# A change to a kernel

A Trainium2 kernel in raw Bass. Each change is traced through the code before it is run; then its result is given, and at the end why.

## The inputs

From the reference program:

~~~python
D_MODEL = 1024
BATCH = 1
SEQ = 256
DEPTH = 1
MIX_WIDTH = D_MODEL
HEAD_DIM = 64
ATTN_WIDTH = MIX_WIDTH // 2
N_ATTN_HEADS = ATTN_WIDTH // HEAD_DIM
CONV_WIDTH = MIX_WIDTH - ATTN_WIDTH
CONV_GROUPS = 8
CONV_KERNEL = 31
MOBA_BLOCK = 256
MOBA_TOPK = 3
Q_CHUNK = 32
N_BUCKETS = 32
MAX_DISTANCE = 1024
FFN_HIDDEN = 2816
FFN_CONV = 3
EPS = 1e-6
NEG = -1e30
kernel_name = "hymba_moba_conformer_convffn_adaln"
_drawn_inputs = setup_inputs
def setup_inputs(seed: int = 0) -> dict:
    key = jax.random.key(seed)
    ks = jax.random.split(key, 20)
    D, F = D_MODEL, FFN_HIDDEN
    n_in = 3 * ATTN_WIDTH + 2 * CONV_WIDTH
    nrm = jax.random.normal
    f32 = jnp.float32
    return {
        "x": nrm(ks[0], (BATCH, SEQ, D), f32),
        "c": nrm(ks[1], (BATCH, D), f32),
        "rel_bias": 0.5 * nrm(ks[2], (N_ATTN_HEADS, N_BUCKETS), f32),
        "ada_w": 0.5 * D ** -0.5 * nrm(ks[3], (DEPTH, D, 6 * D), f32),
        "ada_b": 0.02 * nrm(ks[4], (DEPTH, 6 * D), f32),
        "norm1_g": 1.0 + 0.05 * nrm(ks[5], (DEPTH, D), f32),
        "w_in": D ** -0.5 * nrm(ks[6], (DEPTH, D, n_in), f32),
        "q_norm_g": 1.0 + 0.05 * nrm(ks[7], (DEPTH, HEAD_DIM), f32),
        "k_norm_g": 1.0 + 0.05 * nrm(ks[8], (DEPTH, HEAD_DIM), f32),
        "conv_dw_w": CONV_KERNEL ** -0.5 * nrm(ks[9], (DEPTH, CONV_KERNEL, CONV_WIDTH), f32),
        "conv_dw_b": 0.02 * nrm(ks[10], (DEPTH, CONV_WIDTH), f32),
        "conv_norm_g": 1.0 + 0.05 * nrm(ks[11], (DEPTH, CONV_WIDTH), f32),
        "conv_norm_b": 0.02 * nrm(ks[12], (DEPTH, CONV_WIDTH), f32),
        "w_out": MIX_WIDTH ** -0.5 * nrm(ks[13], (DEPTH, MIX_WIDTH, D), f32),
        "norm2_g": 1.0 + 0.05 * nrm(ks[14], (DEPTH, D), f32),
        "w_up": D ** -0.5 * nrm(ks[15], (DEPTH, D, 2 * F), f32),
        "ffn_dw_w": FFN_CONV ** -0.5 * nrm(ks[16], (DEPTH, FFN_CONV, 2 * F), f32),
        "ffn_dw_b": 0.02 * nrm(ks[17], (DEPTH, 2 * F), f32),
        "w_down": F ** -0.5 * nrm(ks[18], (DEPTH, F, D), f32),
    }
def setup_inputs(seed=0):
    import zlib
    import numpy as np
    out = dict(_drawn_inputs(seed))
    spreads = {}
    factors = {'rel_bias': 2.933,
     'ada_b': 2.775,
     'norm1_g': 6.585,
     'q_norm_g': 8.0,
     'k_norm_g': 8.0,
     'conv_dw_b': 8.0,
     'conv_norm_g': 7.189,
     'conv_norm_b': 29.733,
     'norm2_g': 3.757,
     'ffn_dw_b': 8.0}
    for name, (base, spread) in spreads.items():
        noise = np.random.default_rng([zlib.crc32(name.encode()), seed]).standard_normal(out[name].shape)
        drawn = base * np.exp(spread * noise) if base else spread * noise
        out[name] = __import__('jax').numpy.asarray(drawn.astype(out[name].dtype))
    for name, factor in factors.items():
        out[name] = (out[name] * factor).astype(out[name].dtype)
    return out
~~~

## The kernel

This version passes the check below. Parts that the changes do not touch are left out, as marked.

~~~python
import math
from contextlib import ExitStack
import numpy as np
import concourse.bass as bass
from concourse import mybir
D_MODEL, SEQ = 1024, 256
HEADS, HEAD_DIM = 8, 64
CONV_TAPS, FFN_TAPS = 31, 3
FFN_HIDDEN = 2816
N_BUCKETS, MAX_DISTANCE = 32, 1024
EPS, NEG = 1e-6, -1e30
P = 128
KT = D_MODEL // P
ST = SEQ // P
CT = D_MODEL // 2 // P
FT = FFN_HIDDEN // P
SLOT = 2048
ADA_GROUPS = [(0, 1, 2, 3), (4, 5, 10, 11), (6, 7, 8, 9)]
UP_DOWN = [("up", 0), ("up", 1)]
for _i in range(FT // 2):
# ... lines 21 to 28 stand in the diff
          ("ada", 3), ("ada", 4), ("ada", 5), ("ada", 6), ("ada", 7), ("conv", 2)]
_ada = KT
for _s in [("conv", j) for j in range(FIRST, CT)] + [("qk", j) for j in range(CT)] + [("v", 0), ("v", 1)]:
    if _s not in STREAM:
        STREAM.append(_s)
    for _ in range(ADA_AFTER.get(_s, 0)):
        STREAM.append(("ada", _ada))
# ... lines 36 to 42 stand in the diff
RAW, PARTS = 6, 3
PIECE = SLOT // 4
COLS = {}
_at = 0
for _name, _n in [("c", KT), ("norm1_g", KT), ("norm2_g", KT), ("sh1_b", KT), ("sc1_b", KT), ("sh2_b", KT),
                  ("sc2_b", KT), ("conv_w", CT * CONV_TAPS), ("conv_b", CT), ("gn_g", CT), ("gn_b", CT),
                  ("ffn_w", 2 * FT * FFN_TAPS), ("ffn_b", 2 * FT), ("q_g", 1), ("k_g", 1)]:
    COLS[_name] = (_at, _n)
    _at += _n
# ... lines 52 to 58 stand in the diff
    nf = np.maximum(d, 1).astype(np.float32)
    large = exact + (np.log(nf / np.float32(exact)) / np.float32(math.log(MAX_DISTANCE / exact))
# ... lines 61 to 63 left out
def hymba_layer(nc, stream, x_t, x_rows, cols_in, ada_b_gates, rel_bias, out):
# ... lines 65 to 68 left out
    with ctx:
        def sb(name, shape, dt=f32):
            return ctx.enter_context(nc.sbuf_tensor(name, shape, dt))
        def sem(name):
            return ctx.enter_context(nc.semaphore(name))
        bank = [ctx.enter_context(nc.psum_tensor(f"bank{i}", [P, 512], f32)) for i in range(8)]
# ... lines 75 to 78 left out
        xmod = sb("xmod", [P, KT, SEQ])
        act_hi = sb("act_hi", [P, KT, SEQ], f32r)
        act_lo = sb("act_lo", [P, KT, SEQ], f32r)
        xr = sb("xr", [P, ST, D_MODEL])
        gate = sb("gate", [P, 2, D_MODEL])
        cols = sb("cols", [P, N_COLS])
        silu_c = sb("silu_c", [P, KT])
        gates_b = sb("gates_b", [P, 512])
        mod_rows = sb("mod_rows", [P, 512])
        scale = sb("scale", [P, 2, KT])
# ... lines 89 to 91 left out
        ident = sb("ident", [P, P])
        ones = sb("ones", [P, P])
        half_mean = sb("half_mean", [P, P])
        to_group = sb("to_group", [P, 8, 16])
        from_group = sb("from_group", [16, 8, P])
        pick = sb("pick", [P, 1])
        table = sb("table", [HEADS, N_BUCKETS])
        bias_rows = sb("bias_rows", [HEADS, 384])
        bias = sb("bias", [P, HEADS, SEQ])
        glu_gate = sb("glu_gate", [P, 2, SEQ])
        glu = sb("glu", [P, CT, SEQ + CONV_TAPS - 1])
        conv = sb("conv", [P, CT, SEQ])
        gn_stat = sb("gn_stat", [P, ST * 8])
# ... lines 105 to 111 stand in the diff
        q_gain = sb("q_gain", [P, 1])
        v = gate[:, 1, :].rearrange("p (t n) -> p t n", t=ST)
        prob = sb("prob", [P, 3, 384])
        prob_t = sb("prob_t", [P, 2, 384])
        peak = sb("peak", [P, 2 * HEADS])
        npeak = sb("npeak", [P, 2 * HEADS])
        total = sb("total", [P, 2 * HEADS])
        rtotal = sb("rtotal", [P, 2 * HEADS])
# ... lines 120 to 134 left out
        cols_ready, xt_left, xt_right, xr_ready = (sem(s) for s in ("cols_ready", "xt_left", "xt_right", "xr_ready"))
        gates_b_ready, table_ready = sem("gates_b_ready"), sem("table_ready")
        rows_filled, rows_stored, bias_ready = sem("rows_filled"), sem("rows_stored"), sem("bias_ready")
        norm1_copied, norm1_turned, norm1_read, norm1_scale = (
            sem(s) for s in ("norm1_copied", "norm1_turned", "norm1_read", "norm1_scale"))
        pool_step, ones_ready, consts_ready = sem("pool_step"), sem("ones_ready"), sem("consts_ready")
        ada_used, w_used = sem("ada_used"), sem("w_used")
        hi_piece, lo_piece = sem("hi_piece"), sem("lo_piece")
# ... lines 143 to 149 stand in the diff
        sig_ready, glu_ready = sem("sig_ready"), sem("glu_ready")
        tap = sem("tap")
        qk_raw, qk_sq_ready, qk_ssq, qk_std, qk_inverted, qk_turned, qk_rs, qk_bc, qk_normed = (
            sem(s) for s in ("qk_raw", "qk_sq_ready", "qk_ssq", "qk_std", "qk_inverted", "qk_turned", "qk_rs", "qk_bc", "qk_normed"))
        v_ready, rinv_ready, xhat_ready, mixed = sem("v_ready"), sem("rinv_ready"), sem("xhat_ready"), sem("mixed")
        scores, biased, peaked, exped, inverted, normed, turned, turned_copied, attended, att_hi, att_lo = (
            sem(s) for s in ("scores", "biased", "peaked", "exped", "inverted", "normed", "turned", "turned_copied",
                             "attended", "att_hi", "att_lo"))
        gn_mean, gn_centred, gn_sq, gn_ssq, gn_std, gn_inverted, gn_turned, gn_rs, gn_bc, gn_scaled, gn_silu, mix_hi, mix_lo = (
            sem(s) for s in ("gn_mean", "gn_centred", "gn_sq", "gn_ssq", "gn_std", "gn_inverted", "gn_turned", "gn_rs", "gn_bc", "gn_scaled",
                             "gn_silu", "mix_hi", "mix_lo"))
# ... lines 161 to 165 left out
        out_part, out_ready, out_left, stored = sem("out_part"), sem("out_ready"), sem("out_left"), sem("stored")
        def col(name, i=0):
            a, _ = COLS[name]
# ... lines 169 to 172 left out
        def slot(kind, i):
            return raw[:, AT[kind, i] % RAW, :]
        def arrived(eng, kind, i):
            n = AT[kind, i]
            eng.wait_ge(raw_ready[n % RAW], 16 * (n // RAW + 1))
# ... lines 178 to 190 stand in the diff
            sp.dma_start(xt[:, 0:KT // 2, :], x_t[:, 0:KT // 2, :]).then_inc(xt_left, 16)
            sp.dma_start(xt[:, KT // 2:, :], x_t[:, KT // 2:, :]).then_inc(xt_right, 16)
            sp.dma_start(cols[:, :], cols_in).then_inc(cols_ready, 16)
            for n, (kind, i) in enumerate(STREAM):
                if n >= RAW:
                    k0, i0 = STREAM[n - RAW]
                    if k0 == "ada":
                        sp.wait_ge(ada_used, i0 + 1)
                    else:
                        sp.wait_ge(lo_done, SP_AT[k0, i0] + 1)
                sp.dma_start(raw[:, n % RAW, :], stream[n]).then_inc(raw_ready[n % RAW], 16)
                if (kind, i) == ("v", 1):
# ... lines 203 to 209 stand in the diff
            for i in range(2 * ST - 1):
                sp.wait_ge(out_ready, i + 1)
# ... lines 212 to 216 left out
        def _(pool):
# ... lines 218 to 252 left out
            for k in range(POOL_LOWS):
# ... lines 254 to 257 left out
                nc.gpsimd.tensor_tensor(act_lo[:, k, :], xmod[:, k, :], act_hi[:, k, :].bitcast(f32),
                                        ALU.subtract).then_inc(xn_lo_pool, 1)
            fill_rows(buckets[27:])
# ... lines 261 to 267 stand in the diff
            for t in range(ST):
                pool.wait_ge(x2_part, 2 * t + 1)
                nc.gpsimd.tensor_tensor(xr[:, t, 0:512], xr[:, t, 0:512], tmp[:, 2 * t, :], ALU.add).then_inc(x2_left, 1)
            for k in range(1, KT, 2):
                pool.wait_ge(xn2_hi, k + 1)
                nc.gpsimd.tensor_tensor(act_lo[:, k, :], xt[:, k, :], act_hi[:, k, :].bitcast(f32),
                                        ALU.subtract).then_inc(xn2_lo_pool, 1)
            pool.wait_ge(out_part, 2 * ST)
# ... lines 276 to 278 left out
        def _(act):
            def split_hi(m):
                if m >= len(SPLIT):
                    return
                arrived(act, *SPLIT[m])
                if m >= PARTS:
                    act.wait_ge(w_used, m - PARTS + 1)
                nc.scalar.activation(w_hi[:, m % PARTS, :], slot(*SPLIT[m]), ACT.Copy).then_inc(hi_done, 1)
# ... lines 287 to 326 left out
            def qk_raw_out(j):
                act.wait_ge(w_used, SP_AT["qk", j] + 1)
                nc.scalar.activation(qk[:, j, :], bank[j % 2][:, :], ACT.Copy).then_inc(qk_raw, 1)
                if j >= 2:
                    act.wait_ge(qk_ssq, j - 1)
                nc.scalar.activation(qk_sq[:, j % 2, :], bank[j % 2][:, :], ACT.Square).then_inc(qk_sq_ready, 1)
            def after(m):
                kind, i = SPLIT[m]
                if kind == "conv":
                    conv_gate(i)
# ... lines 337 to 342 stand in the diff
            for m in range(SP_AT["v", 1] + 1):
                if m >= 1:
                    after(m - 1)
                if 1 <= m <= SP_AT["v", 1] - 2:
                    split_hi(m + 2)
            def exps(h):
                for t, (a, b, _) in enumerate(ROWS):
# ... lines 350 to 353 left out
            def turn_copy(h):
# ... lines 355 to 357 left out
                nc.scalar.activation(prob_t[:, h % 2, :], bank[2][:, 0:384], ACT.Copy).then_inc(turned_copied, 1)
            def att_hi_part(j):
# ... lines 360 to 368 stand in the diff
                    nc.scalar.activation(xmod[:, CT + j, :], conv[:, j, :], ACT.Silu, bias=col("gn_b", j)).then_inc(gn_silu, 1)
            nc.scalar.activation(half2[:, 0:1], eps[:, :], ACT.Exp)
            act.wait_ge(w_used, SP_AT["v", 1] + 1)
            for t in range(ST):
                nc.scalar.activation(v[:, t, :], bank[4 + t][:, :], ACT.Copy).then_inc(v_ready, 1)
            exps(0)
            for h in range(HEADS):
                if h % 2 == 0 and h >= 2:
                    att_hi_part(h // 2 - 1)
                if h + 1 < HEADS:
# ... lines 379 to 390 stand in the diff
                t = i // 2
                if i == 2 * ST - 1:
                    act.wait_ge(x2_half, t + 1)
                    act.wait_ge(x2_sq_last, 1)
                    nc.scalar.activation(rms2[:, t:t + 1], ssq2[:, i:i + 1], ACT.Sqrt, scale=1.0 / D_MODEL,
# ... lines 396 to 413 left out
            for k in range(KT):
                act.wait_ge(x2_turned, k - k % 2 + 2)
                nc.scalar.activation(xt[:, k, :], bank[k // 2][:, (k % 2) * SEQ:(k % 2) * SEQ + SEQ], ACT.Identity,
                                     scale=scale[:, 1, k:k + 1], bias=shift[:, 1, k:k + 1]).then_inc(xn2_full, 1)
            split_hi(SP_AT["up", 2])
            def tap_two(t):
# ... lines 420 to 422 left out
                for g in range(2):
                    nc.scalar.activation(ug[:, t % 2, g, :], bank[4 + 2 * (t % 2) + g][:, 0:SEQ], ACT.Identity,
                                         scale=col("ffn_w", (g * FT + t) * FFN_TAPS + 2),
# ... lines 426 to 447 left out
        def _(dve):
            def split_lo(m):
                if m >= len(SPLIT):
                    return
                dve.wait_ge(hi_done, m + 1)
                arrived(dve, *SPLIT[m])
                if m >= PARTS:
                    dve.wait_ge(w_used, m - PARTS + 1)
                nc.vector.tensor_tensor(w_lo[:, m % PARTS, :], slot(*SPLIT[m]),
                                        w_hi[:, m % PARTS, :].bitcast(f32), ALU.subtract).then_inc(lo_done, 1)
# ... lines 458 to 473 left out
            def xn_low(k):
                dve.wait_ge(xn_full, k + 1)
                dve.wait_ge(xn_hi, k + 1)
                nc.vector.tensor_tensor(act_lo[:, k, :], xmod[:, k, :], act_hi[:, k, :].bitcast(f32),
                                        ALU.subtract).then_inc(xn_lo, 1)
            def norm1_columns(k):
                dve.wait_ge(norm1_turned, k + 1)
                columns = bank[6 + k % 2]
                nc.vector.tensor_tensor(shift[:, 0, k:k + 1], columns[:, 2 * k:2 * k + 1], col("sh1_b", k), ALU.add)
                nc.vector.tensor_tensor(scale[:, 0, k:k + 1], columns[:, 2 * k + 1:2 * k + 2], col("sc1_b", k),
                                        ALU.add).then_inc(norm1_read, 1)
                dve.wait_ge(norm1_read, k + 1)
# ... lines 486 to 497 stand in the diff
                                        cols_of("sc2_b").rearrange("p (q j) -> p q j", q=2), ALU.add).then_inc(mod_cols_read, 1)
                dve.wait_ge(mod_cols_read, 1)
                nc.vector.scalar_tensor_tensor(scale[:, 1, :], scale[:, 1, :], 1.0, cols_of("norm2_g"), ALU.add,
                                               ALU.mult).then_inc(mod_cols_read, 1)
                dve.wait_ge(mod_cols_read, 2)
            for k in range(KT):
                nc.vector.tensor_tensor(xt[:, k, :], xt[:, k, :], rinv[:, :], ALU.mult).then_inc(xhat_ready, 1)
# ... lines 505 to 517 left out
            def taps(n):
                for n_tap in range(done_taps[0], min(done_taps[0] + n, len(TAPS))):
                    j, i = TAPS[n_tap]
                    if glus[0] <= j:
                        return
                    w = col("conv_w", j * CONV_TAPS + i)
                    if i == 0:
                        dve.wait_ge(glu_ready, j + 1)
                        nc.vector.tensor_scalar(conv_sum(j), glu[:, j, 0:SEQ], w, col("conv_b", j), ALU.mult,
# ... lines 527 to 534 stand in the diff
                kind, j = SPLIT[m]
                if kind == "conv":
                    dve.wait_ge(sig_ready, j + 1)
                    nc.vector.tensor_tensor(glu[:, j, CONV_TAPS - 1:], bank[4 + j if j < FIRST else j % 2][:, SEQ:2 * SEQ],
                                            glu_gate[:, j % 2, :], ALU.mult).then_inc(glu_ready, 1)
                    glus[0] += 1
            dve.wait_ge(consts_ready, 1)
            for m in range(SP_AT["v", 0] + 1):
                if m >= 1:
# ... lines 544 to 563 stand in the diff
                    nc.vector.tensor_copy(act_hi[:, CT + j, :], xmod[:, CT + j, :]).then_inc(mix_hi, 1)
                for j in range(CT):
                    dve.wait_ge(mix_hi, j + 1)
                    nc.vector.tensor_tensor(act_lo[:, CT + j, :], xmod[:, CT + j, :], act_hi[:, CT + j, :].bitcast(f32),
                                            ALU.subtract).then_inc(mix_lo, 1)
            def qk_normalise(j):
                dve.wait_ge(qk_bc, j + 1)
# ... lines 571 to 591 stand in the diff
                    dve.wait_ge(turned, h - 2)
                for t, (a, b, c) in enumerate(ROWS):
                    n = 2 * h + t
                    nc.vector.tensor_tensor_reduce(prob[:, h % 3, a:b], bank[h % 2][:, a:b], bias[:, h, SEQ - 1 - c::-1],
                                                   1.0, 2 * NEG, ALU.add, ALU.max, peak[:, n:n + 1]).then_inc(biased, 1)
                dve.wait_ge(biased, 2 * h + 2)
                nc.vector.tensor_scalar(npeak[:, 2 * h:2 * h + 2], peak[:, 2 * h:2 * h + 2], -1.0, None,
                                        ALU.mult).then_inc(peaked, 1)
            def normalise(h):
# ... lines 601 to 603 left out
                for t, (a, b, _) in enumerate(ROWS):
                    n = 2 * h + t
                    last = nc.vector.tensor_scalar(prob[:, h % 3, a:b], prob[:, h % 3, a:b], rtotal[:, n:n + 1], None,
                                                   ALU.mult)
                last.then_inc(normed, 1)
            def att_lo_part(j):
                dve.wait_ge(att_hi, j + 1)
                nc.vector.tensor_tensor(act_lo[:, j, :], bank[3][:, 0:SEQ], act_hi[:, j, :].bitcast(f32),
                                        ALU.subtract).then_inc(att_lo, 1)
            dve.wait_ge(bias_ready, 16)
            add_bias(0)
# ... lines 615 to 645 stand in the diff
                nc.vector.reciprocal(rinv2[:, t:t + 1], rms2[:, t:t + 1]).then_inc(x2_rs, 1)
                dve.wait_ge(x2_rs, t + 1)
                nc.vector.tensor_scalar(diag[:, t, :], ident[:, :], rinv2[:, t:t + 1], None, ALU.mult).then_inc(x2_diag, 1)
            def gated_mixer(i):
                half = slice((i % 2) * 512, (i % 2) * 512 + 512)
                dve.wait_ge(mixed, i + 1)
                nc.vector.tensor_tensor(tmp[:, i, :], bank[OUT_BANK + i][:, :], gate[:, 0, half], ALU.mult).then_inc(x2_part, 1)
            for t in range(ST):
# ... lines 654 to 658 left out
                nc.vector.tensor_tensor(xr[:, t, 512:], xr[:, t, 512:], tmp[:, 2 * t + 1, :], ALU.add).then_inc(x2_right, 1)
            dve.wait_ge(x2_right, ST)
# ... lines 661 to 667 stand in the diff
                if k % 2 == 1:
                    dve.wait_ge(xn2_hi, k)
                    nc.vector.tensor_tensor(act_lo[:, k - 1, :], xt[:, k - 1, :], act_hi[:, k - 1, :].bitcast(f32),
                                            ALU.subtract).then_inc(xn2_lo, 1)
# ... lines 672 to 704 left out
            for i in range(2 * ST - 1):
                half = slice((i % 2) * 512, (i % 2) * 512 + 512)
# ... lines 707 to 721 left out
        def _(pe):
# ... lines 723 to 734 left out
                pe.wait_ge(hi_done, m + 1)
# ... lines 736 to 750 stand in the diff
                last.then_inc(mod_cols_ready, 1)
            def keep_clock(n, to):
                for _ in range(n):
                    nc.tensor.transpose(bank[to][:, 0:P], ident[:, :], ident[:, :])
            pe.wait_ge(ones_ready, 1)
            for _ in range(8):
                nc.tensor.matmul(bank[3][:, 0:P], ones[:, :], ones[:, :], start=True, stop=True)
# ... lines 758 to 825 left out
            def pair(m, to):
                for c in range(2):
                    for k in range(KT):
                        last = product(bank[to][:, c * SEQ:(c + 1) * SEQ], weights(m, k * 2 * P + c * P, P),
# ... lines 830 to 839 stand in the diff
                pe.wait_ge(glu_ready, j - 1)
                pair(m, j % 2)
                later_ada(("conv", j))
            def qk_squares(j):
                pe.wait_ge(qk_sq_ready, j + 1)
                for t in range(ST):
                    for part in range(2):
# ... lines 847 to 857 left out
            for j in range(CT):
                m = SP_AT["qk", j]
                ready(m)
                if j < 2:
                    pe.wait_ge(glu_ready, CT - 1 + j)
                else:
                    pe.wait_ge(qk_sq_ready, j - 1)
                pair(m, j % 2)
                if j >= 1:
                    qk_squares(j - 1)
# ... lines 868 to 905 stand in the diff
            def v_half(i, t):
                m = SP_AT["v", i]
                ready(m)
                for k in range(KT // 2):
                    kk = i * KT // 2 + k
# ... lines 911 to 939 stand in the diff
                    last = nc.tensor.matmul(bank[h % 2][:, a:b], qk[r, j, t * P:(t + 1) * P], qk[r, j, SEQ:SEQ + b - a],
                                            start=True, stop=True)
                last.then_inc(scores, 1)
            def head_turn(h):
# ... lines 944 to 949 stand in the diff
                last.then_inc(turned, 1)
            def head_values(h):
                pe.wait_ge(turned_copied, h + 1)
                r = slice(64 * (h % 2), 64 * (h % 2) + 64)
                if h % 2 == 0 and h >= 2:
                    pe.wait_ge(att_lo, h // 2)
                nc.tensor.matmul(bank[3][r, 0:SEQ], v[:, 0, h * 64:(h + 1) * 64], prob_t[:, h % 2, 0:SEQ],
# ... lines 957 to 966 stand in the diff
                if k >= CT:
                    pe.wait_ge(mix_lo, k - CT + 1)
                else:
                    pe.wait_ge(att_lo, k + 1)
                for b in banks:
                    t, n = b // 2, b % 2
                    last = product(bank[OUT_BANK + b][:, :], acts(k, t * P, P),
                                   weights(m, (i % 2) * D_MODEL + n * 512, 512), i == 0, i == KT - 1)
# ... lines 975 to 1020 stand in the diff
                    out_part(7, [b]).then_inc(mixed, 1)
# ... lines 1022 to 1028 stand in the diff
                pe.wait_ge(x2_diag, t + 1)
                pe.wait_ge(x2_left, t + 1)
                pe.wait_ge(x2_right, t + 1)
                for k in range(KT):
                    last = nc.tensor.matmul(bank[k // 2][:, (k % 2) * SEQ + t * P:(k % 2) * SEQ + (t + 1) * P],
                                            xr[:, t, k * P:(k + 1) * P], diag[:, t, :], start=True, stop=True)
# ... lines 1035 to 1057 left out
            def up(t):
# ... lines 1059 to 1086 left out
def _layout(x, c, rel_bias, ada_w, ada_b, norm1_g, w_in, q_norm_g, k_norm_g, conv_dw_w, conv_dw_b, conv_norm_g,
# ... lines 1088 to 1095 left out
    ada = a["ada_w"][0].reshape(KT, P, 12, 512)
# ... lines 1097 to 1153 left out
~~~

## The check

Each version is built for the chip and then run in the instruction-level simulator with its race detector on. The run must end, and the outputs must be finite and agree with the reference within bounds. A version can fail by a data race, a semaphore race, a deadlock, NaN or inf, wrong values, a read of memory that it has not written, or a refusal by the build. The simulator fills memory that was never written with NaN and refuses most reads of bytes that still belong to an earlier tile.

## Change 1, to the kernel above

~~~diff
--- before.py
+++ after.py
@@ -21,8 +21,11 @@
     if _i + 1 < FT // 2:
         UP_DOWN += [("up", 2 * _i + 2), ("up", 2 * _i + 3)]
     UP_DOWN += [("down", _i)]
-ADA_AFTER = {("conv", 2): 1, ("conv", 3): 1, ("qk", 0): 1, ("qk", 1): 1, ("qk", 2): 1, ("qk", 3): 2}
-ADA_AT_HEAD = (2, 2, 1)
+ADA_AFTER = {("conv", 2): 2, ("conv", 3): 2, ("qk", 0): 2, ("qk", 1): 2, ("qk", 2): 2, ("qk", 3): 2}
+ADA_IN_V = (1, 1)
+ADA_AT_HEAD = (1, 1)
+TAPS_A_TILE = 13
+TAPS_AT_HEAD = (2, 8, 6)
 SHARED_K = 3
 FIRST = 2
 STREAM = [("ada", 0), ("conv", 0), ("ada", 1), ("ada", 2), ("conv", 1),
@@ -36,7 +39,7 @@
         _ada += 1
 ADA_LATE = range(_ada, 3 * KT)
 STREAM += [("ada", n) for n in ADA_LATE] + [("out", j) for j in range(4)] + UP_DOWN
-OUT_TILES = [0, 1, 4, 5, 6, 7, 2, 3]
+OUT_TILES = list(range(KT))
 SPLIT = [x for x in STREAM if x[0] != "ada"]
 AT = {x: n for n, x in enumerate(STREAM)}
 SP_AT = {x: m for m, x in enumerate(SPLIT)}
@@ -52,7 +55,6 @@
 N_COLS = _at
 TAPS = [(t, i) for p in (0, 2) for i in range(CONV_TAPS) for t in (p, p + 1)]
 PAIR_TAPS = (len(TAPS) // 2, len(TAPS))
-CONV_BANK = (7, 3)
 def bucket_ranges():
     d = np.arange(SEQ)
     exact = N_BUCKETS // 2
@@ -105,7 +107,7 @@
         gn_inv = sb("gn_inv", [P, ST * 8])
         gn_rstd = sb("gn_rstd", [8, SEQ])
         qk = sb("qk", [P, CT, 2 * SEQ])
-        qk_sq = gate[:, 0, :].rearrange("p (a b) -> p a b", a=2)
+        qk_sq = xr[:, 0, :].rearrange("p (a b) -> p a b", a=2)
         qk_stat = sb("qk_stat", [P, ST * 16])
         qk_inv = sb("qk_inv", [P, ST * 16])
         qk_rstd = sb("qk_rstd", [16, SEQ])
@@ -143,7 +145,7 @@
         hi_done, lo_done = sem("hi_done"), sem("lo_done")
         silu_c_ready, xsq_left, xsq_right, ssq_ready, rms_ready = (
             sem(s) for s in ("silu_c_ready", "xsq_left", "xsq_right", "ssq_ready", "rms_ready"))
-        mod_done, mod_rows_ready, mod_cols_ready = sem("mod_done"), sem("mod_rows_ready"), sem("mod_cols_ready")
+        mod_rows_ready, mod_cols_ready = sem("mod_rows_ready"), sem("mod_cols_ready")
         mod_cols_read = sem("mod_cols_read")
         gate_bc, gate_ready, gate2_ready = sem("gate_bc"), sem("gate_ready"), sem("gate2_ready")
         xn_full, xn_hi, xn_lo, xn_lo_pool = (sem(s) for s in ("xn_full", "xn_hi", "xn_lo", "xn_lo_pool"))
@@ -178,13 +180,16 @@
         def parts(m):
             return w_hi[:, m % PARTS, :], w_lo[:, m % PARTS, :]
         def conv_sum(j):
-            return bank[CONV_BANK[j // 2]][:, (j % 2) * SEQ:(j % 2) * SEQ + SEQ]
+            return conv[:, j, :]
         POOL_LOWS = 5
         ROWS = [(0, P, P), (P, 384, 0)]
-        GN_BANK = (6, 5)
+        QK_BANK = (0, 1, 3, 2)
         OUT_BANK = 4
-        HIGH_AT_HEAD = {0: SP_AT["out", 0], 2: SP_AT["out", 1], 4: SP_AT["out", 2], 5: SP_AT["out", 3], 6: SP_AT["up", 0]}
-        LOW_AT_HEAD = {1: SP_AT["out", 0], 4: SP_AT["out", 1], 5: SP_AT["out", 2], 6: SP_AT["out", 3], 7: SP_AT["up", 0]}
+        gn_sums = bank[2][:, 384:384 + ST * 8]
+        gn_area = bank[3][:, SEQ:2 * SEQ]
+        gn_rows = [bank[t][0:8, 384:512] for t in range(ST)]
+        HIGH_AT_HEAD = {0: SP_AT["out", 0], 2: SP_AT["out", 1], 4: SP_AT["out", 2], 5: SP_AT["out", 3]}
+        LOW_AT_HEAD = {0: SP_AT["out", 0], 3: SP_AT["out", 1], 5: SP_AT["out", 2], 6: SP_AT["out", 3]}
         block = ctx.enter_context(nc.Block())
         @block.sync
         def _(sp):
@@ -203,7 +208,7 @@
                     sp.wait_ge(rows_stored, 16)
                     sp.dma_start(bias[:, :, :], bass.AP(toeplitz_rows.tensor, 0, [[1, P], [384, HEADS], [1, SEQ]])
                                  ).then_inc(bias_ready, 16)
-                if (kind, i) == ("qk", 3):
+                if (kind, i) == ("conv", 3):
                     sp.dma_start(gates_b[:, :], ada_b_gates).then_inc(gates_b_ready, 16)
                 if (kind, i) == ("up", 0):
                     sp.dma_start(xr[:, :, :], x_rows).then_inc(xr_ready, 16)
@@ -261,7 +266,7 @@
             pool.wait_ge(rows_filled, 2 + len(buckets))
             pool.dma_start(toeplitz_rows, bias_rows[:, :]).then_inc(rows_stored, 16)
             for g in range(2):
-                pool.wait_ge(gn_centred, g + 1)
+                pool.wait_ge(gn_centred, 1 if g == 0 else 3)
                 nc.gpsimd.tensor_tensor(xmod[:, 2 * g:2 * g + 2, :], conv[:, 2 * g:2 * g + 2, :],
                                         conv[:, 2 * g:2 * g + 2, :], ALU.mult).then_inc(gn_sq, 1)
             pool.wait_ge(xr_ready, 16)
@@ -337,6 +342,9 @@
                 elif kind == "qk":
                     qk_raw_out(i)
                     if i == CT - 1:
+                        for n, b in enumerate((3, 5)):
+                            act.wait_ge(gate_bc, n + 1)
+                            nc.scalar.activation(gate[:, 0, n * 512:n * 512 + 512], bank[b][:, :], ACT.Copy).then_inc(gate_ready, 1)
                         act.wait_ge(qk_ssq, CT)
                         nc.scalar.activation(qk_stat[:, :], bank[6][:, 0:ST * 16], ACT.Sqrt, scale=1.0 / HEAD_DIM,
                                              bias=eps[:, :]).then_inc(qk_std, 1)
@@ -360,9 +368,16 @@
                 act.wait_ge(attended, 2 * j + 2)
                 nc.scalar.activation(act_hi[:, j, :], bank[3][:, 0:SEQ], ACT.Copy).then_inc(att_hi, 1)
             def gn_deviation():
-                act.wait_ge(gn_ssq, 1)
-                nc.scalar.activation(gn_stat[:, :], bank[6][:, 0:ST * 8], ACT.Sqrt, scale=1.0 / 64,
+                act.wait_ge(gn_ssq, 2)
+                nc.scalar.activation(gn_stat[:, :], gn_sums, ACT.Sqrt, scale=1.0 / 64,
                                      bias=eps[:, :]).then_inc(gn_std, 1)
+            def mod_rows_out():
+                act.wait_ge(ada_used, 3 * KT)
+                nc.scalar.activation(mod_rows[:, :], bank[7][:, :], ACT.Copy).then_inc(mod_rows_ready, 1)
+            def gn_rstd_out():
+                for t in range(ST):
+                    act.wait_ge(gn_turned, 1)
+                    nc.scalar.activation(gn_rstd[:, t * P:(t + 1) * P], gn_rows[t], ACT.Copy).then_inc(gn_rs, 1)
             def gn_swish():
                 for j in range(CT):
                     act.wait_ge(gn_scaled, j + 1)
@@ -379,12 +394,16 @@
                     exps(h + 1)
                 turn_copy(h)
                 if h == 1:
+                    mod_rows_out()
+                elif h == 5:
                     gn_deviation()
-                if h == 4:
-                    gn_swish()
+                elif h == 6:
+                    gn_rstd_out()
                 if h in HIGH_AT_HEAD:
                     split_hi(HIGH_AT_HEAD[h])
             att_hi_part(CT - 1)
+            gn_swish()
+            split_hi(SP_AT["up", 0])
             nc.scalar.activation(half2[:, 0:1], eps[:, :], ACT.Sqrt)
             split_hi(SP_AT["up", 1])
             for i in range(2 * ST):
@@ -486,12 +505,9 @@
                 nc.vector.scalar_tensor_tensor(scale[:, 0, k:k + 1], scale[:, 0, k:k + 1], 1.0, col("norm1_g", k), ALU.add,
                                                ALU.mult).then_inc(norm1_scale, 1)
                 dve.wait_ge(norm1_scale, k + 1)
-            def mod_rows_out():
-                dve.wait_ge(mod_done, 2)
-                nc.vector.tensor_copy(mod_rows[:, :], bank[7][:, :]).then_inc(mod_rows_ready, 1)
             def norm2_columns():
                 dve.wait_ge(mod_cols_ready, 1)
-                turned_rows = bank[4][:, :].rearrange("p (j q r) -> p q j r", j=4, q=4)
+                turned_rows = bank[7][:, :].rearrange("p (j q r) -> p q j r", j=4, q=4)
                 nc.vector.tensor_tensor(shift[:, 1, :].rearrange("p (q j) -> p q j", q=2), turned_rows[:, 0:2, :, 0],
                                         cols_of("sh2_b").rearrange("p (q j) -> p q j", q=2), ALU.add)
                 nc.vector.tensor_tensor(scale[:, 1, :].rearrange("p (q j) -> p q j", q=2), turned_rows[:, 2:4, :, 0],
@@ -527,8 +543,7 @@
                                                 ALU.add).then_inc(tap, 1)
                     else:
                         dve.wait_ge(tap, TAPS.index((j, i - 1)) + 1)
-                        to = conv_sum(j) if i < CONV_TAPS - 1 else conv[:, j, :]
-                        nc.vector.scalar_tensor_tensor(to, glu[:, j, i:i + SEQ], w, conv_sum(j),
+                        nc.vector.scalar_tensor_tensor(conv_sum(j), glu[:, j, i:i + SEQ], w, conv_sum(j),
                                                        ALU.mult, ALU.add).then_inc(tap, 1)
                     done_taps[0] = n_tap + 1
             def after(m):
@@ -544,20 +559,26 @@
                     after(m - 1)
                 if 1 <= m <= SP_AT["v", 1] - 2:
                     split_lo(m + 2)
-                if 2 <= m:
-                    taps(14)
-            def gn_centre(g):
-                dve.wait_ge(gn_mean, g + 1)
-                dve.wait_ge(tap, PAIR_TAPS[g])
-                both = conv[:, 2 * g:2 * g + 2, :].rearrange("p a b -> p (a b)")
-                nc.vector.tensor_tensor(both, both, bank[GN_BANK[g]][:, :], ALU.subtract).then_inc(gn_centred, 1)
+                if m == SP_AT["qk", 2]:
+                    dve.wait_ge(ada_used, 2 * KT)
+                    dve.wait_ge(gates_b_ready, 16)
+                    nc.vector.tensor_tensor(gates_b[:, :], bank[2][:, :], gates_b[:, :], ALU.add).then_inc(mod_rows_ready, 1)
+                if m >= 2:
+                    taps(TAPS_A_TILE)
+            def gn_centre_pair():
+                dve.wait_ge(gn_mean, 1)
+                both = conv[:, 0:2, :].rearrange("p a b -> p (a b)")
+                nc.vector.tensor_tensor(both, both, bank[6][:, :], ALU.subtract).then_inc(gn_centred, 1)
+            def gn_centre(j):
+                dve.wait_ge(gn_mean, j)
+                nc.vector.tensor_tensor(conv[:, j, :], conv[:, j, :], gn_area, ALU.subtract).then_inc(gn_centred, 1)
             def gn_scale():
                 dve.wait_ge(gn_sq, 2)
                 for j in range(CT):
                     dve.wait_ge(gn_bc, j // 2 + 1)
                     half = slice((j % 2) * SEQ, (j % 2) * SEQ + SEQ)
                     nc.vector.scalar_tensor_tensor(conv[:, j, :], conv[:, j, :], col("gn_g", j),
-                                                   bank[GN_BANK[j // 2]][:, half], ALU.mult, ALU.mult).then_inc(gn_scaled, 1)
+                                                   bank[j // 2][:, half], ALU.mult, ALU.mult).then_inc(gn_scaled, 1)
             def mix_parts():
                 for j in range(CT):
                     dve.wait_ge(gn_silu, j + 1)
@@ -571,21 +592,16 @@
                 dve.wait_ge(qk_raw, j + 1)
                 for part, gain in enumerate((q_gain[:, :], col("k_g"))):
                     cut = slice(part * SEQ, (part + 1) * SEQ)
-                    nc.vector.scalar_tensor_tensor(qk[:, j, cut], qk[:, j, cut], gain, bank[j % 2][:, cut], ALU.mult,
+                    nc.vector.scalar_tensor_tensor(qk[:, j, cut], qk[:, j, cut], gain, bank[QK_BANK[j]][:, cut], ALU.mult,
                                                    ALU.mult).then_inc(qk_normed, 1)
             dve.wait_ge(qk_std, 1)
             nc.vector.reciprocal(qk_inv[:, :], qk_stat[:, :]).then_inc(qk_inverted, 1)
-            taps(4)
+            taps(2)
             dve.wait_ge(qk_turned, 1)
             nc.vector.tensor_copy(qk_rstd[:, :], bank[6][0:16, SEQ:2 * SEQ]).then_inc(qk_rs, 1)
-            taps(len(TAPS))
-            qk_normalise(0)
-            qk_normalise(1)
-            dve.wait_ge(mod_done, 1)
-            dve.wait_ge(gates_b_ready, 16)
-            nc.vector.tensor_tensor(gates_b[:, :], bank[2][:, :], gates_b[:, :], ALU.add).then_inc(mod_rows_ready, 1)
-            qk_normalise(2)
-            qk_normalise(3)
+            taps(10)
+            for j in range(CT):
+                qk_normalise(j)
             def add_bias(h):
                 dve.wait_ge(scores, h + 1)
                 if h >= 3:
@@ -615,31 +631,31 @@
             add_bias(1)
             for h in range(HEADS):
                 normalise(h)
-                if h == 4:
-                    gn_scale()
+                if 1 <= h < HEADS - 1:
+                    add_bias(h + 1)
+                if h % 2 == 0 and h >= 2:
+                    att_lo_part(h // 2 - 1)
                 if h == 0:
-                    gn_centre(0)
-                    gn_centre(1)
-                elif h + 1 < HEADS:
-                    add_bias(h + 1)
-                if h in (1, 2):
-                    dve.wait_ge(gate_bc, h)
-                    nc.vector.tensor_copy(gate[:, 0, h * 512 - 512:h * 512], bank[4][:, :]).then_inc(gate_ready, 1)
-                if h == 2:
+                    gn_centre_pair()
+                elif h == 2:
+                    norm2_columns()
+                elif h == 4:
+                    gn_centre(2)
+                    gn_centre(3)
+                elif h == 6:
                     dve.wait_ge(gn_std, 1)
                     nc.vector.reciprocal(gn_inv[:, :], gn_stat[:, :]).then_inc(gn_inverted, 1)
-                    mod_rows_out()
-                elif h == 3:
-                    dve.wait_ge(gn_turned, 1)
-                    nc.vector.tensor_copy(gn_rstd[:, :], bank[6][0:8, SEQ:2 * SEQ]).then_inc(gn_rs, 1)
-                    norm2_columns()
-                elif h == 5:
-                    mix_parts()
-                if h % 2 == 0 and h >= 2:
-                    att_lo_part(h // 2 - 1)
                 if h in LOW_AT_HEAD:
                     split_lo(LOW_AT_HEAD[h])
+                if h < len(TAPS_AT_HEAD):
+                    taps(TAPS_AT_HEAD[h])
+                elif h == len(TAPS_AT_HEAD):
+                    taps(len(TAPS))
+            gn_scale()
             att_lo_part(CT - 1)
+            mix_parts()
+            split_lo(SP_AT["up", 0])
+            split_lo(SP_AT["up", 1])
             dve.wait_ge(xr_ready, 16)
             def x2_diagonal(t):
                 dve.wait_ge(x2_std, t + 1)
@@ -661,7 +677,6 @@
             nc.vector.tensor_tensor_reduce(out_rows[:, 2 * ST - 1, :], xr[:, ST - 1, 512:], xr[:, ST - 1, 512:], 1.0, 0.0,
                                            ALU.mult, ALU.add, ssq2[:, 2 * ST - 1:]).then_inc(x2_sq_last, 1)
             x2_diagonal(1)
-            split_lo(SP_AT["up", 1])
             for k in range(KT):
                 dve.wait_ge(xn2_full, k + 1)
                 nc.vector.tensor_copy(act_hi[:, k, :], xt[:, k, :]).then_inc(xn2_hi, 1)
@@ -736,15 +751,10 @@
             def ada(n, to):
                 arrived(pe, "ada", n)
                 k = n % KT
-                if n == 2 * KT:
-                    pe.wait_ge(tap, PAIR_TAPS[0])
                 for q in range(4):
                     last = nc.tensor.matmul(bank[to][32 * q:32 * q + 32, :], silu_c[:, k:k + 1].to_broadcast([P, 32]),
                                             slot("ada", n)[:, 512 * q:512 * q + 512], start=(k == 0), stop=(k == KT - 1))
                 last.then_inc(ada_used, 1)
-            def ada_end(groups):
-                pe.wait_ge(ada_used, groups * KT)
-                nc.tensor.transpose(bank[7 if groups == 2 else 5][:, SEQ:SEQ + P], ident[:, :], ident[:, :]).then_inc(mod_done, 1)
             def turn_mod_rows(to):
                 for j in range(4):
                     last = nc.tensor.transpose(bank[to][:, j * P:(j + 1) * P], mod_rows[:, j * P:(j + 1) * P], ident[:, :])
@@ -830,10 +840,12 @@
                                        acts(k, 0, SEQ), k == 0, k == KT - 1)
                 last.then_inc(w_used, 1)
             ada_at = [KT]
+            def late_ada(n):
+                for _ in range(n):
+                    ada(ada_at[0], 2 if ada_at[0] < 2 * KT else 7)
+                    ada_at[0] += 1
             def later_ada(after):
-                for _ in range(ADA_AFTER.get(after, 0)):
-                    ada(ada_at[0], 2)
-                    ada_at[0] += 1
+                late_ada(ADA_AFTER.get(after, 0))
             for j in range(FIRST, CT):
                 m = SP_AT["conv", j]
                 ready(m)
@@ -868,38 +880,45 @@
                 later_ada(("qk", j))
             def qk_spread(j):
                 pe.wait_ge(qk_rs, 1)
-                if j >= 2:
-                    pe.wait_ge(qk_normed, 2 * (j - 1))
+                if j < 2:
+                    pe.wait_ge(qk_sq_ready, CT)
+                elif j == 2:
+                    pe.wait_ge(gate_ready, 2)
                 else:
-                    pe.wait_ge(qk_sq_ready, CT)
+                    pe.wait_ge(mod_rows_ready, 1)
                 for part in range(2):
-                    last = nc.tensor.matmul(bank[j % 2][:, part * SEQ:(part + 1) * SEQ], from_group[:, 4 * part + j, :],
+                    last = nc.tensor.matmul(bank[QK_BANK[j]][:, part * SEQ:(part + 1) * SEQ], from_group[:, 4 * part + j, :],
                                             qk_rstd[:, :], start=True, stop=True)
                 last.then_inc(qk_bc, 1)
-            def gn_means(g):
-                pe.wait_ge(tap, PAIR_TAPS[g])
+            def gn_means_pair():
+                pe.wait_ge(tap, PAIR_TAPS[0])
                 for c in range(2):
-                    last = nc.tensor.matmul(bank[GN_BANK[g]][:, c * SEQ:(c + 1) * SEQ], half_mean[:, :],
-                                            conv[:, 2 * g + c, :], start=True, stop=True)
+                    last = nc.tensor.matmul(bank[6][:, c * SEQ:(c + 1) * SEQ], half_mean[:, :], conv[:, c, :],
+                                            start=True, stop=True)
                 last.then_inc(gn_mean, 1)
-            def gn_squares():
-                for c in range(CT):
-                    pe.wait_ge(gn_sq, c // 2 + 1)
+            def gn_mean_of(j):
+                pe.wait_ge(tap, PAIR_TAPS[1])
+                if j > 2:
+                    pe.wait_ge(gn_centred, j - 1)
+                nc.tensor.matmul(gn_area, half_mean[:, :], conv[:, j, :], start=True, stop=True).then_inc(gn_mean, 1)
+            def gn_squares(g):
+                pe.wait_ge(gn_sq, g + 1)
+                for c in range(2 * g, 2 * g + 2):
                     for t in range(ST):
                         a = t * 8 + 2 * c
-                        last = nc.tensor.matmul(bank[6][:, a:a + 2], xmod[:, c, t * P:(t + 1) * P],
+                        last = nc.tensor.matmul(gn_sums[:, a:a + 2], xmod[:, c, t * P:(t + 1) * P],
                                                 to_group[:, 0, 0:2], start=True, stop=True)
                 last.then_inc(gn_ssq, 1)
             def gn_turn():
                 pe.wait_ge(gn_inverted, 1)
                 for t in range(ST):
-                    last = nc.tensor.transpose(bank[6][0:8, SEQ + t * P:SEQ + (t + 1) * P], gn_inv[:, t * 8:(t + 1) * 8],
-                                               ident[:, :])
+                    last = nc.tensor.transpose(gn_rows[t], gn_inv[:, t * 8:(t + 1) * 8], ident[:, :])
                 last.then_inc(gn_turned, 1)
             def gn_spread():
-                pe.wait_ge(gn_rs, 1)
+                pe.wait_ge(gn_rs, ST)
+                pe.wait_ge(biased, 2 * HEADS)
                 for c in range(CT):
-                    last = nc.tensor.matmul(bank[GN_BANK[c // 2]][:, (c % 2) * SEQ:(c % 2) * SEQ + SEQ],
+                    last = nc.tensor.matmul(bank[c // 2][:, (c % 2) * SEQ:(c % 2) * SEQ + SEQ],
                                             from_group[0:8, c, :], gn_rstd[:, :], start=True, stop=True)
                     if c % 2 == 1:
                         last.then_inc(gn_bc, 1)
@@ -911,29 +930,27 @@
                     last = product(bank[4 + t][:, :], acts(kk, t * P, P), weights(m, k * 512, 512),
                                    kk == 0, kk == KT - 1)
                 return last
-            def late_ada(n):
-                for _ in range(n):
-                    ada(ada_at[0], 2 if ada_at[0] < 2 * KT else 7)
-                    ada_at[0] += 1
-                    if ada_at[0] == 2 * KT:
-                        ada_end(2)
+            def spread_gate(n, to):
+                nc.tensor.matmul(bank[to][:, :], ones[32 * n:32 * n + 1, :],
+                                 gates_b[32 * n:32 * n + 1, :], start=True, stop=True,
+                                 tile_position=(32 * n, 0)).then_inc(gate_bc, 1)
+            pe.wait_ge(mod_rows_ready, 1)
+            spread_gate(0, 3)
+            spread_gate(1, 5)
             v_half(0, 0)
             qk_squares(CT - 1)
+            pe.wait_ge(gate_ready, 2)
             v_half(0, 1).then_inc(w_used, 1)
+            late_ada(ADA_IN_V[0])
             qk_turn()
-            if ada_at[0] == 2 * KT:
-                ada_end(2)
-            late_ada(3)
-            qk_spread(0)
-            qk_spread(1)
             v_half(1, 0)
-            late_ada(1)
-            qk_spread(2)
-            qk_spread(3)
+            late_ada(ADA_IN_V[1])
+            for j in range(CT):
+                qk_spread(j)
             v_half(1, 1).then_inc(w_used, 1)
             def head_scores(h):
                 j, r = h // 2, slice(64 * (h % 2), 64 * (h % 2) + 64)
-                pe.wait_ge(qk_normed, max(2 * (j + 1), 2 * CT if h < 2 else 0))
+                pe.wait_ge(qk_normed, max(2 * (j + 1), 2 * (h + 1)))
                 if h >= 2:
                     pe.wait_ge(biased, 2 * (h - 1))
                 for t, (a, b, _) in enumerate(ROWS):
@@ -944,6 +961,8 @@
                 pe.wait_ge(normed, h + 1)
                 if h >= 1:
                     pe.wait_ge(turned_copied, h)
+                else:
+                    pe.wait_ge(qk_normed, 2 * CT)
                 for t in range(3):
                     last = nc.tensor.transpose(bank[2][:, t * P:(t + 1) * P], prob[:, h % 3, t * P:(t + 1) * P],
                                                ident[:, :])
@@ -957,10 +976,6 @@
                                  start=True, stop=False)
                 nc.tensor.matmul(bank[3][r, P:SEQ], v[:, 1, h * 64:(h + 1) * 64], prob_t[:, h % 2, SEQ:384],
                                  start=False, stop=True).then_inc(attended, 1)
-            def spread_gate(n):
-                nc.tensor.matmul(bank[4 if n < 2 else 2 + n][:, :], ones[32 * n:32 * n + 1, :],
-                                 gates_b[32 * n:32 * n + 1, :], start=True, stop=True,
-                                 tile_position=(32 * n, 0)).then_inc(gate_bc, 1)
             def out_part(i, banks=range(2 * ST)):
                 m, k = SP_AT["out", i // 2], OUT_TILES[i]
                 ready(m)
@@ -975,46 +990,40 @@
                 return last
             head_scores(0)
             head_scores(1)
-            gn_means(0)
-            pe.wait_ge(v_ready, ST)
-            gn_means(1)
+            gn_means_pair()
+            late_ada(ADA_AT_HEAD[0])
             for h in range(HEADS):
                 if 1 < h + 1 < HEADS:
                     head_scores(h + 1)
                 head_turn(h)
                 if h == 0:
-                    spread_gate(0)
+                    late_ada(ADA_AT_HEAD[1])
                 elif h == 1:
-                    gn_squares()
+                    gn_squares(0)
                 elif h == 2:
-                    pe.wait_ge(gate_ready, 1)
-                    spread_gate(1)
+                    pe.wait_ge(mod_rows_ready, 2)
+                    turn_mod_rows(7)
+                    pe.wait_ge(v_ready, ST)
+                    pe.wait_ge(gn_centred, 1)
+                    out_part(0, [0, 1, 2])
                 elif h == 3:
-                    pe.wait_ge(mod_rows_ready, 2)
-                    pe.wait_ge(gate_ready, 2)
-                    turn_mod_rows(4)
-                    keep_clock(7, 5)
+                    pe.wait_ge(mod_cols_read, 2)
+                    out_part(0, [3])
+                    gn_mean_of(2)
+                elif h == 4:
+                    gn_mean_of(3)
+                    out_part(1).then_inc(w_used, 1)
+                elif h == 5:
+                    gn_squares(1)
+                elif h == 6:
+                    out_part(2)
+                    gn_turn()
+                else:
                     gn_spread()
-                elif h == 4:
-                    pe.wait_ge(mod_cols_read, 2)
-                    out_part(0, [0, 3])
-                    pe.wait_ge(gn_scaled, CT)
-                    out_part(0, [1, 2])
-                elif h == 5:
-                    out_part(1).then_inc(w_used, 1)
-                    out_part(2)
-                elif h == 6:
-                    out_part(3).then_inc(w_used, 1)
-                    out_part(4)
-                else:
-                    out_part(5).then_inc(w_used, 1)
-                if h < len(ADA_AT_HEAD):
-                    late_ada(ADA_AT_HEAD[h])
-                    if h == len(ADA_AT_HEAD) - 1:
-                        ada_end(3)
                 head_values(h)
-                if h == 2:
-                    gn_turn()
+            out_part(3).then_inc(w_used, 1)
+            out_part(4)
+            out_part(5).then_inc(w_used, 1)
             for t in range(ST):
                 out_part(6, [2 * t, 2 * t + 1])
                 for b in (2 * t, 2 * t + 1):
@@ -1022,7 +1031,7 @@
             nc.tensor.transpose(bank[3][:, 0:P], ident[:, :], ident[:, :]).then_inc(w_used, 1)
             for n in range(2):
                 pe.wait_ge(x2_part, n + 1)
-                spread_gate(2 + n)
+                spread_gate(2 + n, 4 + n)
             pe.wait_ge(biased, 2 * HEADS)
             pe.wait_ge(att_lo, CT)
             for t in range(ST):
~~~

### Trace

1. The hunks, in order.
- Tables: `ADA_AFTER` 2 each, `ADA_IN_V`, `ADA_AT_HEAD = (1, 1)`, tap counts. `OUT_TILES` becomes 0..7.
- `CONV_BANK` goes; `conv_sum` becomes `conv[:, j, :]` in SBUF.
- `qk_sq` moves from `gate[:, 0, :]` to `xr[:, 0, :]`; `mod_done` goes.
- `QK_BANK = (0, 1, 3, 2)`; `gn_sums` is bank 2 columns 384:400, `gn_area` bank 3 columns 256:512, `gn_rows` banks 0 and 1 columns 384:512.
- The sync queue loads `gates_b` after conv 3. Pool waits `gn_centred` 1, then 3.
- ACT takes the gate copies, `mod_rows_out` and `gn_rstd_out`; `gn_swish` follows the heads.
- DVE adds `gates_b` at qk 2, centres in three steps, and moves `gn_scale` and `mix_parts` past the heads.
- PE: gates spread into banks 3 and 5 before v; norm steps and out parts are placed anew among the heads.

2. Does every ada tile get used in stream order? Indices 8..19 follow conv 2 to qk 3, 20 and 21 fall in v, 22 and 23 at the heads: 24 in all. Stream positions: v1 29, a20 30, a23 33, out0 34, up0 38, up1 39. With `RAW` 6, a20 needs a17 used, a21 needs qk 3 split, out0 needs v0 split, out2 needs a20, up0 needs a22. Each is met by earlier PE or DVE work.

3. Can the early gate deadlock? The DVE add waits `ada_used` 16, reached after qk 1. It increments `mod_rows_ready`; PE waits 1, spreads into banks 3 and 5, and ACT copies at `gate_bc` 1 and 2. At loop trip v0 ACT has already issued the splits for v0 and v1, so `v_half(0, 0)` is not held. `qk_squares(3)` comes before PE's `gate_ready` 2 wait. No cycle.

4. Two engines increment `mod_rows_ready`. Can value 1 come from ACT? ACT waits `ada_used` 24, and PE issues ada 23 only after its own wait for 1. Only DVE can supply the first.

5. Is `qk_sq` in `xr` overwritten early? The `xr` load follows up0, which waits `ada_used` 23; ada 22 comes after `qk_squares(3)` on PE, and matmuls complete in order. The old contents are spent. Other users of `xr` in left-out lines cannot be seen.

6. Taps: DVE trips m = 2..8 issue 7 × 13 = 91, then 2 and 10 give 103, heads 0..2 give 105, 113, 119, and head 3 finishes 124. `gn_means_pair` needs 62, reached at m = 6 (65). `gn_mean_of(2)` at PE head 3 needs 124, and DVE reaches that without needing `head_values(3)`. Satisfied.

7. Spread banks: qk 2 into bank 3 waits `gate_ready` 2; qk 3 into bank 2 waits the `gates_b` add. Heads 0 and 1 wait `qk_normed` 2 and 4, releasing banks 0 and 1; `head_turn(0)` waits 8, releasing banks 2 and 3.

8. Weight slots: out0 is split 10 and needs `w_used` 8; out2 needs 10, out3 needs 11, given by `out_part(1)` at head 4, while ACT asks at head 5 and DVE at head 6. up0 needs 12 (`out_part(3)`), up1 needs 13 (`out_part(5)`, which needs `mix_lo` 2, issued before DVE's up0 split). No circle.

9. Banks 4..7 at heads 2 and 3: bank 7 is copied before `turn_mod_rows(7)`; `v_ready` releases 4 and 5, `gn_centred` 1 releases 6, `mod_cols_read` 2 releases 7. All closed.

10. Bank 2 is now shared between head transposes (0:384) and `gn_sums`. At head 1 PE issues `head_turn(1)`, whose last transpose increments `turned`, and then `gn_squares(0)`. That one waits only
`pe.wait_ge(gn_sq, g + 1)`,
a Pool increment dependent on `gn_centred` 1 from DVE head 0. Meanwhile ACT's `turn_copy(1)` reads `bank[2][:, 0:384]`. What holds the matmuls into columns 384:388 and 392:396 until that read ends? `turned_copied` 2 is waited on only in `head_turn(2)`, later. The `turned_copied` 1 wait in `head_turn(1)` covers the copy before. So a PE write and an ACT read of one bank, all quadrants, are unordered.

11. Bytes are disjoint; does that save it? The Trainium skill's PSUM page says a TensorE write and a ScalarE read in one bank and quadrant collide even at disjoint columns, and must be guarded by bank × quadrant. It does not save it.

12. The same at head 5: `gn_squares(1)` waits `gn_sq` 2 and not `turned_copied` 6. Then ACT's `gn_deviation` reads `gn_sums` after `turn_copy(5)`; `head_turn(6)` waits `turned_copied` 6 and `normed` 7, both reachable before that read ends. Another open pair on bank 2.

13. Bank 3: does `gn_mean_of(2)` meet att readers? PE already passed `att_lo` 1, so head pair 0 is read out. `gn_centre(2)` follows `att_lo_part(1)`, which implies `attended` 4, so `head_values(3)` is finished. But `gn_centre(3)` reads `gn_area` while PE goes through `out_part(1)` to `head_values(4)`, which waits `turned_copied` 5 and `att_lo` 2 but never `gn_centred` 3. Open again, PE write against DVE read, quadrants 0 and 1.

14. Banks 0 and 1 for `gn_rows`: `gn_turn` waits `gn_inverted`, which DVE issues after `add_bias(7)`, so both score banks are read. `gn_spread` waits `gn_rs` 2 and `biased` 16. Closed.

15. Values: out tiles may come in any order with `i == 0` starting; `gn_mean_of` starts between complete groups in bank 3, so clearing bits harms no sum. No wrong value is found there.

16. Ranking: no deadlock or semaphore race appears. The first fault is `gn_squares(0)` against `turn_copy(1)` on bank 2, then the pairs at heads 4, 5 and 6. The forecast is a data race by PSUM bank conflict; the doubt is whether the check judges by bank or only by bytes, for the bytes themselves are ordered.

Verdict before the run: it fails with a data race (chance of passing: 39 in 100).

### Result

The version failed with a data race.

~~~text
PsumBankConflict: PSUM bank conflict (core 0): Activation READ(bank2) and the earlier PE WRITE(bank2) both use PSUM bank 2, partitions 0-31, and nothing orders them: the earlier instruction is PE instruction #656 and engine Activation is only synchronized with PE instructions through #652.
Prior Instruction I-2708 :  PE Matmult out=[dt.float32@bank2_set+394:[[512, 128], [1, 2]]] in=[dt.float32@to_group_set:[[128, 128], [1, 2]], dt.float32@xmod_set+384:[[2048, 128], [1, 128]]] start_tensor_calc=True stop_tensor_calc=True tile_size=(128, 128) tile_position=(0, 0)  update:S[gn_ssq]++1
Current Instruction I-449 : ACT Activation wait:S[turned]>=2 out=[dt.float32@prob_t_set+384:[[768, 128], [1, 384]]] in=[dt.float32@bank2_set:[[512, 128], [1, 384]], 0, 1, 0] func=ActivationFunctionType.Copy  update:S[turned_copied]++1
~~~

## Trying a fix

Step 10 found it: PE #656, column 394, is the last matmul of `gn_squares(0)`; Activation's `turn_copy(1)` waits `turned` 2, hence #652, the last transpose of `head_turn(1)`. `turned_copied` must hold the squares. The waits that steps 12 and 13 found missing are added too.

~~~diff
--- before.py
+++ after.py
@@ -904,4 +904,5 @@
             def gn_squares(g):
                 pe.wait_ge(gn_sq, g + 1)
+                pe.wait_ge(turned_copied, 4 * g + 2)
                 for c in range(2 * g, 2 * g + 2):
                     for t in range(ST):
@@ -1014,6 +1015,8 @@
                     gn_mean_of(3)
                     out_part(1).then_inc(w_used, 1)
+                    pe.wait_ge(gn_centred, 3)
                 elif h == 5:
                     gn_squares(1)
+                    pe.wait_ge(gn_std, 1)
                 elif h == 6:
                     out_part(2)
~~~

Copies 2 and 6 now end before the squares of heads 1 and 5. `gn_std` 1 covers the read of `gn_sums` before `head_turn(6)`, and `gn_centred` 3 covers `gn_area` before `head_values(4)`. Each awaited step needs only PE work already issued, so no circle is seen. The remaining risk is a later conflict that the run never reached, or one in left-out lines. Chance of passing: 79 in 100.

The patched version deadlocked.

~~~text
DeadlockException: Deadlock detected!
simulate(): machine quiescent with 10 timeline(s) still parked — deadlock:
  Core 0: PE is stuck at I-2746 (EventSemaphore, just before kernel.py:958): qk_normed (Sem154) is 8 and must be >= 10. Everything found on this core that adds to it has run; DVE I-1220 (TensorScalarPtr, kernel.py:595) is the last in program order.
  Core 0: DVE is stuck at I-1310 (EventSemaphore, just before kernel.py:611): scores (Sem159) is 4 and must be >= 5. PE I-2748 (Matmult, kernel.py:958) would add 1, but comes 2 instructions after I-2746, where PE is stuck; 3 more instructions would add to it.
  Core 0: ACT is stuck at I-465 (Activation, kernel.py:360): peaked (Sem161) is 4 and must be >= 5. DVE I-1314 (TensorScalarPtr, kernel.py:614) would add 1, but comes 5 instructions after I-1310, where DVE is stuck; 3 more instructions would add to it.
[cut]
~~~

### A second try, on top of the first

The bank 2 conflict is gone, and a deadlock that it hid now shows. PE I-2746 wants `qk_normed` 10, but the semaphore ends at 8: `qk_normalise` adds two for each of four `j`. The change made the wait in `head_scores` `max(2 * (j + 1), 2 * (h + 1))`, which gives 2, 4, 6, 8 and then 10 at head 4. DVE waits for `scores` 5 in `add_bias(4)` and ACT for `peaked` 5 behind it; the rest of the message is cut. The term `2 * (h + 1)` has work only for heads 0 and 1, whose banks 0 and 1 hold the spreads until counts 2 and 4. From head 2 on, `2 * (j + 1)` covers the operands, and `head_turn(0)` has waited for 8. So the term is limited to `h < 2`. The other printed waits of the change stay within their totals: `gn_centred` 3, `gn_mean` 3, `gn_rs` 2, `tap` 124.

~~~diff
--- before.py
+++ after.py
@@ -952,5 +952,5 @@
             def head_scores(h):
                 j, r = h // 2, slice(64 * (h % 2), 64 * (h % 2) + 64)
-                pe.wait_ge(qk_normed, max(2 * (j + 1), 2 * (h + 1)))
+                pe.wait_ge(qk_normed, max(2 * (j + 1), 2 * (h + 1) if h < 2 else 0))
                 if h >= 2:
                     pe.wait_ge(biased, 2 * (h - 1))
~~~

The waits become 2, 4, 4, 4, 6, 6, 8, 8, all within the total of 8, so `head_scores(4)` proceeds and `scores` 5 follows. Score banks stay guarded by `biased`. Heads 4 to 7 and the tail have not yet run. Their waits on `gn_centred`, `gn_std`, `gn_inverted` and `mix_lo` recount without a circle, but a conflict there or in left-out lines may still appear. Chance of passing: 77 in 100.

The patched version passed the check.

The run confirms that the added waits (three lines, of which the one in `gn_squares` runs twice) and the limit on `qk_normed` together pass the check; it was not run on a chip. The patch cures both faults and keeps the whole plan of the change, but no wait was tested alone. It orders two steps more than the rule asks: `head_values(5)` and `head_scores(7)` also wait for `gn_std` 1, which only `head_turn(6)` needs, so that wait could stand just before `head_turn(6)`.

## Why change 1 failed

The deciding rule, in the message and the Trainium skill's PSUM page, is that two engines may not use one bank and quadrant unordered, even at disjoint columns. By that page, a chip would raise `PSUM_COLLISION` and mostly return wrong reads if the accesses overlap. Before change 1 the sums went to bank 6, which `head_turn` does not use; `gn_sums = bank[2][:, 384:384 + ST * 8]` took that separation away.

The second fault was a count. A wait for at least a value ends only if the increments that can precede it reach that value. Before the change the wait was `max(2 * (j + 1), 2 * CT if h < 2 else 0)`, which never goes above 8, the total of `qk_normed`.

The trace in hindsight. The forecast of a data race was right, by the real cause. Steps 10 and 11 decided it: no wait on `turned_copied` 2 before the matmuls, and the rule goes by bank.

False in step 10: "`turned_copied` 2 is waited on only in `head_turn(2)`"; `head_values(1)` waits for it first, still after `gn_squares(0)`. False in step 16: "the bytes themselves are ordered"; they are disjoint, 384:396 against 0:384, and unordered. Also false there: "no deadlock or semaphore race appears". Step 7 recounted `qk_normed` for heads 0 and 1 alone, and the changed wait asks too much from head 4 on. The race ended the first run before that showed.

The result settles the doubt whether the check judges by bank. The pairs of steps 12 and 13 follow from the code but were not run to a report; the patched version orders them by `turned_copied` 6, `gn_std` 1 and `gn_centred` 3. Step 5 leaves other uses of `xr` in left-out lines open.

To carry over. When a change moves a small result into spare columns of a PSUM bank that another engine uses, check that every two accesses by different engines to one quadrant of that bank are ordered, one way or the other, since disjoint columns do not separate them. When it changes a wait's count inside a loop, evaluate the count for every index against the semaphore's total.
